# A change to a kernel

A Trainium2 kernel in Tile for eight cores. Each change is traced through the code before it is run; then its result is given, and at the end why.

## The inputs

From the reference program:

~~~python
D_MODEL = 1024
BATCH = 1
SEQ = 256
DEPTH = 2
ATTN_HEADS = 8
ATTN_HEAD_DIM = 64
ATTN_WIDTH = ATTN_HEADS * ATTN_HEAD_DIM
POOL_WINDOWS = (2, 4, 8, 16)
POOL_GROUPS = len(POOL_WINDOWS)
POOL_GROUP_DIM = 64
POOL_WIDTH = POOL_GROUPS * POOL_GROUP_DIM
SSM_GROUPS = 16
SSM_GROUP_DIM = 16
SSM_STATE = 64
SSM_WIDTH = SSM_GROUPS * SSM_GROUP_DIM
MIX_WIDTH = ATTN_WIDTH + POOL_WIDTH + SSM_WIDTH
Q_BLOCK = 128
Q_OFF = 0
K_OFF = Q_OFF + ATTN_WIDTH
V_OFF = K_OFF + ATTN_WIDTH
F_OFF = V_OFF + ATTN_WIDTH
P_OFF = F_OFF + ATTN_HEADS
S_OFF = P_OFF + POOL_WIDTH
N_IN = S_OFF + SSM_WIDTH
FFN_DIM = 2816
N_EXPERTS = 8
TOP_K = 2
EXPERT_DIM = 3584
N_DENSE = (DEPTH + 1) // 2
N_MOE = DEPTH // 2
RMS_EPS = 1e-6
DT_MIN = 1e-3
DT_MAX = 1e-1
NEG_INF = -1e30
kernel_name = "hybrid_fox_pool_s5_moe_trunk"
~~~

## The kernel

This version passes the check below. Parts that the changes do not touch are left out, as marked.

~~~python
from contextlib import ExitStack
import ml_dtypes
import numpy as np
import concourse.bass as bass
from concourse import mybir
from concourse.kernels.custom_comms.mesh import tile_mesh_alltoall_device
BF = mybir.dt.bfloat16
F16 = mybir.dt.float16
F32 = mybir.dt.float32
ACT = mybir.ActivationFunctionType
ALU = mybir.AluOpType
AX = mybir.AxisListType
# ... lines 13 to 15 left out
EPS = 1e-6
MAGIC = 12582912.0
ET = mybir.EngineType
LNEXP = "natural_log_exp_and_others"
# ... lines 20 to 40 left out
def _const_bf16():
# ... lines 42 to 47 left out
    bones = (branch[:, None] == branch[None, :]) / width[None, :]
# ... lines 49 to 66 left out
def kernel(tc, ins, outs):
# ... lines 68 to 81 left out
    ):
        def psA():
            return pp.tile([128, 512], F32, tag="pa", bufs=4, name="pa")
        def psD():
            return pp.tile([128, 512], F32, tag="pd", bufs=4, name="pd")
        def four_banks(tag):
            return [pp.tile([128, 512], F32, tag=tag, bufs=4, name="bank") for _ in range(4)]
# ... lines 89 to 93 left out
        class Carve:
            def __init__(self):
                self.t, self.off = ap.tile([128, 2944], F32, tag="S", name="scr"), 0
# ... lines 97 to 104 left out
        def bulk(dst, src):
            d = nc.sync.dma_start(out=dst, in_=src)
            if len(in_flight) >= 4:
                tc.add_manual_dep(d.ins, in_flight[-4].ins.name, SYNC, reason="few bulk loads in flight")
            if resume:
                tc.add_manual_dep(d.ins, resume.pop().ins.name, SYNC, reason="behind an exchange")
            in_flight.append(d)
        def win_pieces(w, l):
            src = ins["w_in"][l].rearrange("(k p) n -> p k n", p=128)
            yield w[:, :, 264:296], src[:, :, bass.ds(pid * 32 + 1800, 32)]
            yield w[:, :, 256:257], src[:, :, bass.ds(pid + 1536, 1)]
            for dst, off in ((128, pid * 64 + 1024), (192, (pid // 2) * 64 + 1544), (0, pid * 64), (64, pid * 64 + 512)):
                yield w[:, :, dst:dst + 64], src[:, :, bass.ds(off, 64)]
        def new_win():
            return wp.tile([128, 8, 512], BF, tag="win", name="win")
        def wout_pieces(l):
            w = big["wout"] = wp.tile([128, 8, 1024], BF, tag="wout", name="wout")
            src = ins["w_out"][l]
# ... lines 123 to 127 left out
        def ffn_pieces():
# ... lines 129 to 133 left out
            for dst, key in ((ffg, "ffn_w_gate"), (ffu, "ffn_w_up")):
                src = ins[key][0].rearrange("(k p) n -> p k n", p=128)
                for h in range(4):
                    yield dst[:, 2 * h:2 * h + 2, :], src[:, 2 * h:2 * h + 2, :]
            for k in range(2):
                yield ffd[:, k, :], ins["ffn_w_down"][0, 128 * k:128 * k + 128]
            yield ffd[0:96, 2, :], ins["ffn_w_down"][0, 256:352]
        def gu_pieces(c):
            pair = [wp.tile([128, 8, 512], BF, tag=f"{key}{c}", name=f"w{c}") for key in ("moe_w_gate", "moe_w_up")]
            wgu.append(pair)
            for w, key in zip(pair, ("moe_w_gate", "moe_w_up")):
                for e in range(2):
# ... lines 146 to 148 left out
                    src = ins[key][0, e].rearrange("(k p) n -> p k n", p=128)[:, :, lo - 1792 * e:hi - 1792 * e]
                    step = 2 if hi - lo == 512 else 4
                    for k in range(0, 8, step):
                        yield w[:, k:k + step, lo - 512 * c:hi - 512 * c], src[:, k:k + step, :]
        def wd_pieces(n, tag):
            src = ins["moe_w_down"][0].rearrange("e (k p) n -> p (e k) n", p=128)
            w = wp.tile([128, n, 1024], BF, tag=tag, name="wd")
            k0 = len(wd)
            wd.extend(w[:, k] for k in range(n))
            for k in range(n):
                yield w[:, k, :], src[:, k0 + k, :]
        def all_pieces():
# ... lines 161 to 165 left out
            yield from win_pieces(big["win1"], 1)
# ... lines 167 to 174 left out
            yield from wd_pieces(4, "win")
        queue = all_pieces()
        def pump(n, after=None):
            if after is not None:
                resume.append(nc.scalar.copy(out=tick[0:after.shape[0]], in_=after))
            for _ in range(n):
                piece = next(queue, None)
                if piece is not None:
                    bulk(*piece)
        tick = cp.tile([128, 1], F32, name="tick")
        C0 = Carve()
        hall0 = ap.tile([128, 8, 256], F16, tag="h4", bufs=2, name="hall")
        first = ExitStack()
        def open_gather(hall):
            return tc.collective(replica_groups=GROUPS, shared_outs=[hall[:, 0:4, :], hall[:, 4:8, :]], sems=2)
        cc0 = first.enter_context(open_gather(hall0))
        xraw = C0(1024, BF)[0:32, :]
        nc.sync.dma_start(out=xraw, in_=ins["x"][0])
        pid = nc.partition_id()
        cb = cp.tile([128, 768], BF, name="cb")
        nc.scalar.dma_start(out=cb[:], in_=cb_d[:, :])
        prow = cp.tile([128, 128], BF, name="prow")
        nc.vector.memset(prow[:], 0.0)
# ... lines 198 to 211 stand in the diff
        bones, ones1k = cb[:, 512:640], cb[:, 640:768]
        onesb = cb[:, 256:384]
        iota, iota1 = ci[:, 0:256], ci[:, 1:257]
        idh = cp.tile([128, 128], F16, name="idh")
        identh = idh[:]
        tab = wp.tile([128, 4096], F32, tag="tab", name="tab")
        wglu = tab[:, 0:2048].bitcast(BF).rearrange("p (l r n) -> p l r n", l=2, r=8)
        tab_at = [2048]
        def intab(n, dtype):
            w = n if dtype == F32 else n // 2
            a = tab[:, tab_at[0]:tab_at[0] + w]
            tab_at[0] += (w + 7) // 8 * 8
            assert tab_at[0] <= 4096
            return a if dtype == F32 else a.bitcast(dtype)
        braw = intab(128, BF).rearrange("p (l n h) -> p l n h", l=2, n=2)
        craw = intab(512, BF)[0:32].rearrange("p (l n h) -> p l n h", l=2, n=2)
        nc.vector.memset(braw, 0.0)
# ... lines 229 to 238 stand in the diff
        for k in range(8):
            if k % 4 == 0:
                pt = pp.tile([128, 4, 32], BF, tag="pa", bufs=4, name="ptx")
# ... lines 242 to 249 stand in the diff
            nc.tensor.transpose(ptp[:, 0:hi - lo], prow[lo:hi, :], identb[lo:hi, lo:hi])
            nc.vector.tensor_copy(out=par[:, lo:hi], in_=ptp[:, 0:hi - lo])
        def gvec(n, l):
            return par[:, n * 16 + l * 8:n * 16 + l * 8 + 8]
        nc.scalar.preload_act_table_set(LNEXP)
        load_par(0, 16)
        def stay_warm(n):
            t = psD()
            for _ in range(n):
                nc.tensor.matmul(t[:], identb, cb[:, 0:512], start=True, stop=True)
        def over_t(v):
# ... lines 261 to 267 stand in the diff
            else:
                nc.scalar.activation(out=sq[:], in_=src3, func=ACT.Square)
# ... lines 270 to 282 stand in the diff
        def prenorm_gather(n, l, n_pump):
            hall = ap.tile([128, 8, 256], F16, tag="h4", bufs=2, name="hall")
# ... lines 285 to 295 stand in the diff
                nc.vector.tensor_tensor(
                    out=h[:, ks, :], in0=t[:, ks, :], in1=r[:].unsqueeze(1).to_broadcast([128, 4, 32]), op=ALU.mult
                )
                inc.append(
                    cc.remote_dma_broadcast_einops(
                        hall[:, ks, :].rearrange("p k (r t) -> p k r t", r=8), h[:, ks, :], remote_sem=cc.sems[i], repeat="R p k t -> S p k R t"
                    )
                )
            if n_pump:
                pump(n_pump, h[:, 4, 0:1])
# ... lines 306 to 316 stand in the diff
            bulk(dst, src)
        for n, sfx in enumerate(("re", "im")):
            for g in range(2):
                nc.sync.dma_start(
                    out=craw[16 * g:16 * g + 16, :, n, 64 * g:64 * g + 64],
                    in_=ins["ssm_c_" + sfx][:, g].rearrange("l h p -> h l p"),
                )
        pump(2)
        sd = cp.tile([128, 4], BF, name="sd")
        nc.sync.dma_start(out=sd[0:32, 0:2].unsqueeze(2), in_=ins["ssm_d"].rearrange("l g (h o) -> (g h) l o", o=1))
        nc.sync.dma_start(out=sd[64:96, 2:4].unsqueeze(2), in_=ins["pool_scale"].rearrange("l (p o) -> p l o", o=1))
        apool = intab(384, F16)
        nc.sync.dma_start(out=apool, in_=cp_d[bass.ds((pid // 2) * 128, 128), :])
        pump(1)
        pw = cp.tile([64, 2, 32], BF, name="pw")
        for l in range(2):
            nc.sync.dma_start(
# ... lines 334 to 341 stand in the diff
        sv = cp.tile([128, 2, 16], F32, name="sv")
        def col(i, n=1):
            return sv[:, :, i:i + n]
        def ts(out, in0, a, b, op0, op1, eng=nc.vector):
            eng.tensor_scalar(out=out, in0=in0, scalar1=a, scalar2=b, op0=op0, op1=op1)
        are, aim = spf[:, :, 0:1], spf[:, :, 1:2]
        nc.scalar.activation(out=col(0), in_=spf[:, :, 2:3], func=ACT.Exp)
        TT(out=col(1), in0=are, in1=col(0), op=ALU.mult)
        TT(out=col(2), in0=aim, in1=col(0), op=ALU.mult)
        nc.scalar.activation(out=col(3), in_=col(1), func=ACT.Exp)
# ... lines 352 to 360 stand in the diff
        rn = [C0(512, F32).rearrange("p (n t) -> p n t", n=2), ph1[:, 1]]
        def turns(l, eng):
            for n, shift in ((0, 0.25), (1, 0.0)):
# ... lines 364 to 429 stand in the diff
            nc.gpsimd.tensor_copy(out=sdf[64:96, 2:4], in_=sd[64:96, 2:4])
            for l in range(2):
                ts(dd[:, l, :], identb[0:32, 0:32], sdf[0:32, l:l + 1], 0.0, ALU.mult, ALU.add, nc.gpsimd)
        def mixer(l, hT, win, n_pump):
            def tok(k, b):
                return hT[:, k, 128 * b:128 * (b + 1)]
            C = Carve()
            mine = ap.tile([128, 256], F16, tag="mine", name="mine")
            uT = C(256, F16)[0:32]
            p_u, p_tok, p_qk = psA(), psA(), psA()
            for ks in (range(4), range(4, 8)):
# ... lines 441 to 449 stand in the diff
                            p_tok[:, 256 * b:256 * b + 129], tok(k, b), win[:, k, 128:257], start=(k == 0 and b == 0), stop=(k == 7 and b == 1)
                        )
                if ks[0]:
                    p_bu = psD()
                    bu = p_bu[:].rearrange("p (n t) -> p n t", n=2)
# ... lines 455 to 461 stand in the diff
            fz = tokv[:, :, 128:129]
            z = ap.tile([128, 2], F32, tag="z", name="z")
            za = ap.tile([128, 2], F32, tag="za", name="za")
# ... lines 465 to 480 stand in the diff
            nc.vector.tensor_tensor(out=zs[:, 1, :], in0=z[:], in1=zh[:], op=ALU.subtract)
# ... lines 482 to 492 stand in the diff
            p_s = [psD(), psD()]
            for s in range(2):
                nc.tensor.matmul(p_s[0][:, 0:128], nlb[:, 0, s, :], tri256[:, 0:128], start=(s == 0), stop=False)
            for s in range(2):
                nc.tensor.matmul(p_s[1][:, 0:256], nlb[:, 0, s, :], tri256, start=(s == 0), stop=False)
            nc.tensor.matmul(p_s[0][:, 0:128], identb, maskb, start=False, stop=False)
            for s in range(2):
                nc.tensor.matmul(p_s[1][:, 128:256], nlb[:, 1, s, :], tri256[:, 0:128], start=False, stop=False)
# ... lines 501 to 513 stand in the diff
            spans = ((0, 128), (128, 256))
            def rowmax(b):
                lo, n = spans[b]
                nc.vector.tensor_reduce(out=st[:, b:b + 1], in_=p_s[b][:, 0:n], axis=AX.X, op=ALU.max, negate=True)
            def soft(b):
                lo, n = spans[b]
                nc.scalar.activation(
# ... lines 521 to 539 stand in the diff
                )
            p_t = psA()
            nc.tensor.matmul(p_t[:, 0:128], pr[:, 0:128], dg[:, 0, :], start=True, stop=True)
            nc.tensor.matmul(p_t[:, 128:256], pr[:, 128:256], dg[:, 1, :], start=True, stop=True)
            nc.tensor.matmul(p_t[:, 256:384], pr[:, 256:384], dg[:, 1, :], start=True, stop=True)
            pT = C(384, F16)
            nc.scalar.activation(out=pT, in_=p_t[:, 0:384], func=ACT.Copy)
            dT = C(256, F16)[0:64]
            nc.scalar.activation(out=dT, in_=p_d[0:64, 0:256], func=ACT.Copy)
            p_o = psA()
            nc.tensor.matmul(p_o[0:64, 0:256], vp[:, 0, 0:64], pT[:, 0:256], start=True, stop=False)
            nc.tensor.matmul(p_o[0:64, 128:256], vp[:, 1, 0:64], pT[:, 256:384], start=False, stop=True)
            p_y = psA()
            nc.tensor.matmul(p_y[64:96, 0:256], pw[:, l, :], dT, start=True, stop=True)
            nc.scalar.activation(out=mine[0:64, :], in_=p_o[0:64, 0:256], func=ACT.Copy)
            nc.scalar.activation(out=mine[64:96, :], in_=p_y[64:96, 0:256], func=ACT.Copy, scale=sdf[64:96, 2 + l:3 + l])
            TT(out=t1, in0=zz, in1=two(0), op=ALU.mult)
            TT(out=t2, in0=zz, in1=two(1), op=ALU.mult)
            p_ys = psD()
            ys = p_ys[96:128, 0:256]
            nc.tensor.matmul(ys, dd[:, l, :], uT, start=True, stop=False)
            nc.tensor.matmul(ys, cT[:, l, 0, :], t1[:, 0, :], start=False, stop=False)
            nc.tensor.matmul(ys, cT[:, l, 2, :], t1[:, 1, :], start=False, stop=False)
            nc.tensor.matmul(ys, cT[:, l, 1, :], t2[:, 1, :], start=False, stop=False)
            nc.tensor.matmul(ys, cT[:, l, 2, :], t2[:, 0, :], start=False, stop=True)
# ... lines 565 to 572 stand in the diff
            wout = big["wout"]
            mix = ap.tile([128, 8, 32], F16, tag="mix", name="mix")
            tile_mesh_alltoall_device(
                tc, mix[:].rearrange("p r t -> p (r t)"), mine[:], "R p (S t) -> S p (R t)", replica_groups=GROUPS
            )
            p_g = psA()
            pg = p_g[:, 0:256].rearrange("p (r t) -> p r t", r=8)
            for ro in range(8):
                nc.tensor.matmul(
                    pg[96:128, ro, :], bglu[:, l, 32 * ro:32 * ro + 32], onesb[96:97, 0:32], start=(ro == 0), stop=False
                )
            for ro in range(8):
                for r in range(8):
                    nc.tensor.matmul(
                        pg[96:128, ro, :], wglu[96:128, l, r, 32 * ro:32 * ro + 32], mix[96:128, r, :], start=False, stop=(r == 7 and ro == 7)
                    )
            mf = ap.tile([128, 8, 32], F32, tag="mf", name="mf")
            nc.vector.tensor_copy(out=mf[0:96], in_=mix[0:96])
# ... lines 591 to 600 stand in the diff
                for r_ in range(8):
                    nc.tensor.matmul(po[:, m, :], wout[:, r_, 128 * m:128 * (m + 1)], mn[:, r_, :], start=(r_ == 0), stop=(r_ == 7))
            postnorm_add(po, 1, l)
        def new_part():
            part = ap.tile([128, 2, 8, 4, 32], F16, tag="h4", bufs=2, name="part")
            return [part[:, h] for h in range(2)]
        class Halves:
            def __init__(self, rec):
                self.rec = rec.rearrange("p (h r f) -> p h r f", h=2, r=8)
                self.stack, self.inc = ExitStack(), []
                self.cc = self.stack.enter_context(tc.collective(replica_groups=GROUPS, shared_outs=[self.half(0), self.half(1)], sems=2))
            def half(self, h):
                return self.rec[:, h].rearrange("p r f -> p (r f)")
            def send(self, part):
                h = len(self.inc)
                self.inc.append(
                    self.cc.remote_dma_broadcast_einops(
                        self.half(h), part.rearrange("p s m t -> p (s m t)"), remote_sem=self.cc.sems[h], rearrange="R p (S f) -> S p (R f)"
                    )
                )
            def close(self):
                for h in range(2):
                    self.cc.wait_inc(self.cc.sems[h], self.inc[h], acquire=[self.half(h)])
                self.stack.close()
                return [self.rec[:, h] for h in range(2)]
        def sum_halves(recs):
            p_f = psA()
            for h, rec in enumerate(recs):
                for r in range(8):
                    nc.tensor.matmul(p_f[:, 128 * h:128 * (h + 1)], identb, rec[:, r, :], start=(r == 0), stop=(r == 7))
            return p_f[:, 0:256].rearrange("p (m t) -> p m t", m=8)
        params_rest()
# ... lines 633 to 640 stand in the diff
        for m, w in enumerate((128, 128, 96)):
            p_a, p_b = psA(), psA()
            for ks in (range(4), range(4, 8)):
                for p_h, wt in ((p_a, ffg), (p_b, ffu)):
                    for k in ks:
                        nc.tensor.matmul(p_h[0:w, 0:256], wt[:, k, 128 * m:128 * m + w], hT[:, k, :], start=(k == 0), stop=(k == 7))
            sg = ap.tile([128, 256], F32, tag="sg", bufs=2, name="sg")
            nc.scalar.activation(out=sg[0:w], in_=p_a[0:w, 0:256], func=ACT.Silu)
            nc.vector.tensor_tensor(out=hid[0:w, m, :], in0=sg[0:w], in1=p_b[0:w, 0:256], op=ALU.mult)
        nc.scalar.preload_act_table_set(LNEXP)
        part = new_part()
        for m in range(8):
# ... lines 653 to 655 left out
            src = p_c[:, 0:256].rearrange("p (s t) -> p s t", s=8)
            if m % 2 == 0:
                nc.scalar.activation(out=part[m // 4][:, :, m % 4, :], in_=src, func=ACT.Copy)
            else:
                nc.vector.tensor_copy(out=part[m // 4][:, :, m % 4, :], in_=src)
            if m % 4 == 3:
                halves.send(part[m // 4])
        pump(7, part[1][:, 0, 3, 0:1])
        stay_warm(6)
        postnorm_add(sum_halves(halves.close()), 3, 0)
# ... lines 666 to 672 stand in the diff
        htok = ap.tile([128, 2, 1024], BF, tag="h4", bufs=2, name="htok")
        p_l = psD()
        lg = ap.tile([128, 2, 10], F32, tag="lg", name="lg")
        for h in range(2):
            for b in range(2):
                for k in range(4 * h, 4 * h + 4):
                    nc.tensor.matmul(
                        p_l[:, 10 * b:10 * b + 10], hT[:, k, 128 * b:128 * (b + 1)], router[:, k, :], start=(k == 0 and b == 0), stop=(k == 7 and b == 1)
# ... lines 681 to 683 left out
            for b in range(2):
                p_h = pp.tile([128, 4, 128], F16, tag="pd", bufs=4, name="p_h")
                for k in range(4):
                    nc.tensor.transpose(p_h[:, k, :], hT[:, 4 * h + k, 128 * b:128 * (b + 1)], identh)
                nc.scalar.activation(
                    out=htok[:, b, 512 * h:512 * (h + 1)].rearrange("p (k n) -> p k n", k=4), in_=p_h[:], func=ACT.Copy
                )
        top = ap.tile([128, 2, 8], F32, tag="top", name="top")
        tmp = ap.tile([128, 2, 2, 8], F32, tag="tmp", name="tmp")
# ... lines 693 to 695 left out
        gateh = ap.tile([128, 2, 2], F16, tag="gateh", name="gateh")
        l8 = lg[:, :, 0:8].unsqueeze(2).to_broadcast([128, 2, 2, 8])
        le8 = lg[:, :, 8:10].unsqueeze(3).to_broadcast([128, 2, 2, 8])
        lower = core[:, 0:16].rearrange("p (e j) -> p e j", e=2).unsqueeze(1).to_broadcast([128, 2, 2, 8])
        TT(out=tmp[:], in0=l8, in1=le8, op=ALU.is_equal)
        TT(out=ge[:], in0=l8, in1=le8, op=ALU.is_gt)
        TT(out=tmp[:], in0=tmp[:], in1=lower, op=ALU.mult)
        nc.vector.max(out=top[:, 0, :], in_=lg[:, 0, 0:8])
        TT(out=tmp[:], in0=tmp[:], in1=ge[:], op=ALU.add)
        nc.vector.max(out=top[:, 1, :], in_=lg[:, 1, 0:8])
        nc.vector.tensor_reduce(out=rank[:], in_=tmp[:].rearrange("p b e j -> p (b e) j"), axis=AX.X, op=ALU.add)
        selh = ap.tile([128, 4], F16, tag="selh", name="selh")
        ts(selh[:], rank[:], 1.5, 0.0, ALU.is_lt, ALU.add)
        p_p = psD()
        for b in range(2):
            nc.tensor.matmul(p_p[:, 4:6], onesb, selh[:, 2 * b:2 * b + 2], start=(b == 0), stop=(b == 1))
        nc.tensor.matmul(p_p[:, 0:4], tri256[:, 0:128], selh[:], start=True, stop=False)
        nc.tensor.matmul(p_p[:, 2:4], onesb, selh[:, 0:2], start=False, stop=True)
        stay_warm(2)
        off = ap.tile([128, 4], F32, tag="off", name="off")
        ts(off[:], selh[:], -1000.0, 1000.0, ALU.mult, ALU.add)
        pos = ap.tile([128, 4], F32, tag="pos", name="pos")
        cnt = ap.tile([128, 4], mybir.dt.int32, tag="cnt", name="cnt")
        TT(out=pos[:], in0=p_p[:, 0:4], in1=off[:], op=ALU.add)
        ts(cnt[:, 0:2], p_p[:, 4:6], 1.0, 0.0, ALU.max, ALU.add)
        sel = ap.tile([128, 2, 2, 256], BF, tag="sel", name="sel")
        def select(e, b):
            ts(sel[:, e, b, :], iota1, pos[:, 2 * b + e:2 * b + e + 1], 0.0, ALU.is_equal, ALU.add)
# ... lines 724 to 726 left out
        ts(high[:], cnt[:, 0:2], 128.5, 255.0, ALU.is_gt, ALU.mult)
        ts(cnt[:, 2:4], high[:], 1.0, 0.0, ALU.add, ALU.add)
# ... lines 729 to 741 left out
        S = Carve()
# ... lines 743 to 778 left out
        def spread(m):
            if m in (1, 2):
                select(1, m - 1)
            elif m == 3:
# ... lines 783 to 786 left out
                ts(gateh[:], gate[:, :, 0:2], 0.5, 0.5, ALU.mult, ALU.add)
# ... lines 788 to 793 left out
            elif m in (14, 16):
                e = (m - 14) // 2
                pt = dn[2 * e][:, 0:256].bitcast(BF).rearrange("p (j t) -> p j t", j=2)
                for j in range(2):
                    for b in range(2):
                        nc.tensor.transpose(pt[:, j, 128 * b:128 * (b + 1)], sel[:, e, b, 128 * j:128 * (j + 1)], identb)
# ... lines 800 to 810 left out
        yT = wp.tile([128, 2, 2, 1024], F16, tag="moe_w_gate1", name="yT")
        part = new_part()
        rec = wp.tile([128, 2048], F16, tag="moe_w_up1", name="rec")
        halves = Halves(rec[:])
        def turn(e, m0):
            pt = pp.tile([128, 2, 256], F16, tag="pa", bufs=4, name="pt")
# ... lines 817 to 819 left out
            for j in range(2):
                ts(yT[:, e, j, 128 * m0:128 * m0 + 256], pt[:, j, :], gcol[:, 2 * e + j:2 * e + j + 1], 0.0, ALU.mult, ALU.add)
        def scatter(m0):
# ... lines 823 to 829 left out
            nc.scalar.activation(
                out=part[m0 // 4][:, :, m0 % 4:m0 % 4 + 2, :].rearrange("p s m t -> p m s t"),
                in_=p_c[:].rearrange("p (m s t) -> p m s t", m=2, s=8),
                func=ACT.Copy,
# ... lines 834 to 836 left out
        for e in range(2):
            for m in range(8):
# ... lines 839 to 841 left out
                (nc.vector.tensor_copy if m % 2 else nc.scalar.copy)(out=y[e][:, m, :], in_=o)
                if m % 2 == 0 and m > 0:
                    turn(e, m - 2)
                elif e == 1 and m > 1:
                    scatter(m - 3)
# ... lines 847 to 853 stand in the diff
        oall = [wp.tile([32, 8, 512], BF, tag=t, name="oall") for t in ("wout", "win")]
        with tc.collective(replica_groups=GROUPS, shared_outs=[t[:] for t in oall], sems=2) as cc:
            inc = []
            for h in range(2):
                p_o = pp.tile([128, 512], BF, tag="pa", bufs=4, name="p_o")
                for k in range(4):
                    nc.tensor.transpose(p_o[0:32, 128 * k:128 * (k + 1)], xo[:, 4 * h + k, :], identb)
                (nc.scalar.copy if h else nc.vector.tensor_copy)(out=ob[:, h, :], in_=p_o[0:32, :])
                inc.append(cc.remote_dma_broadcast_einops(oall[h][:], ob[:, h, :], remote_sem=cc.sems[h], repeat="R p f -> S p R f"))
            for h in range(2):
                cc.wait_inc(cc.sems[h], inc[h], acquire=[oall[h][:]])
                nc.sync.dma_start(out=out[0].rearrange("(r p) f -> p r f", p=32)[:, :, 512 * h:512 * (h + 1)], in_=oall[h][:])
~~~

## The check

Each version is built for the chip and then run in the instruction-level simulator with its race detector on. The run must end, and the outputs must be finite and agree with the reference within bounds. A version can fail by a data race, a semaphore race, a deadlock, NaN or inf, wrong values, a read of memory that it has not written, or a refusal by the build. The simulator fills memory that was never written with NaN and refuses most reads of bytes that still belong to an earlier tile. Tile gives a tile its slot at its first write; tiles of one tag take their slots in the order in which the code first writes them, while other ready work may be reordered; a deadlock over slots is found when the kernel is built.

## Change 1, to the kernel above

~~~diff
--- before.py
+++ after.py
@@ -198,14 +198,11 @@
         nc.scalar.dma_start(out=prow[0:16, :], in_=ins["norm_mix_pre"].rearrange("l (k p) -> (l k) p", p=128))
         sp = cp.tile([128, 2, 4], BF, name="sp")
         for g in range(2):
-            nc.gpsimd.dma_start(out=sp[64 * g:64 * g + 64, :, 2:3], in_=ins["ssm_log_dt"][:, g:g + 1].partition_broadcast(64))
-        nc.gpsimd.dma_start(out=sp[:, :, 3:4], in_=ins["b_forget"][:, :].partition_broadcast(128))
+            nc.scalar.dma_start(out=sp[64 * g:64 * g + 64, :, 2:3], in_=ins["ssm_log_dt"][:, g:g + 1].partition_broadcast(64))
+        nc.scalar.dma_start(out=sp[:, :, 3:4], in_=ins["b_forget"][:, :].partition_broadcast(128))
         win = new_win()
         for n, key in enumerate(("ssm_a_re", "ssm_a_im")):
             nc.sync.dma_start(out=sp[:, :, n:n + 1], in_=ins[key].rearrange("l g (p o) -> (g p) l o", o=1))
-        win0 = list(win_pieces(win, 0))
-        for dst, src in win0[:4]:
-            nc.sync.dma_start(out=dst, in_=src)
         ci = cp.tile([128, 264], F32, name="ci")
         nc.scalar.dma_start(out=ci[:], in_=ci_d[:, :])
         identb, tri256, maskb = cb[:, 0:128], cb[:, 128:384], cb[:, 384:512]
@@ -229,10 +226,13 @@
         nc.vector.memset(craw, 0.0)
         for n, sfx in enumerate(("re", "im")):
             for g in range(2):
-                nc.gpsimd.dma_start(
+                nc.sync.dma_start(
                     out=braw[64 * g:64 * g + 64, :, n, 16 * g:16 * g + 16],
                     in_=ins["ssm_b_" + sfx][:, g].rearrange("l p h -> p l h"),
                 )
+        win0 = list(win_pieces(win, 0))
+        for dst, src in win0[:4]:
+            nc.sync.dma_start(out=dst, in_=src)
         core = cp.tile([128, 16], F32, name="core")
         nc.sync.dma_start(out=core[:], in_=ce_d[bass.ds(pid * 128, 128), :])
         xT = ap.tile([128, 8, 32], F32, name="xT")
@@ -242,8 +242,6 @@
             nc.tensor.transpose(pt[:, k % 4, :], xraw[:, 128 * k:128 * (k + 1)], identb[0:32, 0:32])
             if k % 4 == 3:
                 nc.vector.tensor_copy(out=xT[:, k - 3:k + 1, :], in_=pt[:])
-        epst = cp.tile([128, 1], F32, name="epst")
-        nc.vector.memset(epst[:], EPS)
         par = cp.tile([128, 128], F32, name="par")
         def load_par(lo, hi):
             ptp = pp.tile([128, 128], BF, tag="pa", bufs=4, name="ptp")
@@ -261,7 +259,7 @@
             return v.unsqueeze(2).to_broadcast([v.shape[0], 8, 32])
         def over_k(v):
             return v.unsqueeze(1).to_broadcast([v.shape[0], 8, 32])
-        def rstd_of(src3, lhsT, on_vector=False):
+        def sums_of(src3, lhsT, on_vector=False):
             sq = ap.tile([128, 8, 32], BF, tag="sq", bufs=2, name="sq")
             if on_vector:
                 nc.vector.tensor_tensor(out=sq[:], in0=src3, in1=src3, op=ALU.mult)
@@ -270,13 +268,20 @@
             ss = psA()
             for k in range(8):
                 nc.tensor.matmul(ss[:, 0:32], lhsT, sq[:, k, :], start=(k == 0), stop=(k == 7))
-            r = ap.tile([128, 32], F32, tag="rstd", bufs=2, name="rstd")
-            nc.scalar.activation(out=r[:], in_=ss[:, 0:32], func=ACT.Ln, bias=epst[:, 0:1])
-            nc.scalar.activation(out=r[:], in_=r[:], func=ACT.Exp, scale=-0.5)
-            return r
-        def scaled(src3, g, r, dtype, name):
+            return ss
+        def weighted(src3, g):
             t = ap.tile([128, 8, 32], F32, tag="xg", bufs=1, name="xg")
             nc.vector.tensor_tensor(out=t[:], in0=src3, in1=over_t(g), op=ALU.mult)
+            return t
+        def rstd_of(ss):
+            r = ap.tile([128, 32], F32, tag="rstd", bufs=2, name="rstd")
+            nc.vector.tensor_scalar(out=r[:], in0=ss[:, 0:32], scalar1=EPS, scalar2=-0.5, op0=ALU.add, op1=ALU.pow)
+            return r
+        def normed(src3, g, lhsT, dtype, name, on_vector=False, warm=0):
+            ss = sums_of(src3, lhsT, on_vector)
+            t = weighted(src3, g)
+            stay_warm(warm)
+            r = rstd_of(ss)
             o = ap.tile([128, 8, 32], dtype, tag=name, bufs=1, name=name)
             nc.vector.tensor_tensor(out=o[:], in0=t[:], in1=over_k(r[:]), op=ALU.mult)
             return o
@@ -285,11 +290,11 @@
             with open_gather(hall) as cc:
                 send_gather(cc, hall, n, l, n_pump)
             return hall[:]
-        def send_gather(cc, hall, n, l, n_pump=0):
-            r = rstd_of(xT[:], ones1k)
-            stay_warm(10)
-            t = ap.tile([128, 8, 32], F32, tag="xg", bufs=1, name="xg")
-            nc.vector.tensor_tensor(out=t[:], in0=xT[:], in1=over_t(gvec(n, l)), op=ALU.mult)
+        def send_gather(cc, hall, n, l, n_pump=0, warm=10):
+            ss = sums_of(xT[:], ones1k)
+            t = weighted(xT[:], gvec(n, l))
+            stay_warm(warm)
+            r = rstd_of(ss)
             h = ap.tile([128, 8, 32], F16, tag="hown", bufs=1, name="hown")
             inc = []
             for i, ks in enumerate((slice(0, 4), slice(4, 8))):
@@ -306,11 +311,9 @@
             for i, ks in enumerate((slice(0, 4), slice(4, 8))):
                 cc.wait_inc(cc.sems[i], inc[i], acquire=[hall[:, ks, :]])
         def postnorm_add(f3, n, l, dst=None):
-            r = rstd_of(f3, ones1k)
-            stay_warm(4)
-            t = scaled(f3, gvec(n, l), r, F32, "mf")
+            t = normed(f3, gvec(n, l), ones1k, F32, "mf", warm=4)
             nc.vector.tensor_tensor(out=xT[:] if dst is None else dst, in0=xT[:], in1=t[:], op=ALU.add)
-        send_gather(cc0, hall0, 0, 0, -1)
+        send_gather(cc0, hall0, 0, 0, -1, 4)
         first.close()
         hT = hall0[:]
         for dst, src in win0[4:]:
@@ -334,8 +337,24 @@
                 out=pw[:, l, :],
                 in_=ins["pool_w"][l].rearrange("g c d -> (g c) d")[bass.ds((pid // 2) * 64, 64), bass.ds((pid % 2) * 32, 32)],
             )
-        pump(16)
+        for n, key in ((1, "norm_mix_post"), (2, "norm_ffn_pre"), (3, "norm_ffn_post")):
+            nc.sync.dma_start(out=prow[n * 16:(n + 1) * 16, :], in_=ins[key].rearrange("l (k p) -> (l k) p", p=128))
+        pump(2)
+        for l in range(2):
+            nc.sync.dma_start(out=wglu[96:128, l], in_=ins["ssm_w_glu"][l].rearrange("(r p) n -> p r n", p=32))
+        for key, off, w in (("branch_norm_attn", 0, 64), ("branch_norm_pool", 64, 32), ("branch_norm_ssm", 96, 32)):
+            nc.sync.dma_start(out=prow[64:80, off:off + w], in_=ins[key].rearrange("l (r p) -> (l r) p", p=w))
+        pump(2)
+        bglu = intab(512, BF)[96:97].rearrange("p (l n) -> p l n", l=2)
+        nc.sync.dma_start(out=bglu, in_=ins["ssm_b_glu"][:, :].unsqueeze(0))
+        router = cp.tile([128, 8, 10], BF, name="router")
+        nc.sync.dma_start(out=router[:, :, 0:8], in_=ins["moe_router"][0].rearrange("(k p) e -> p k e", p=128))
+        nc.sync.dma_start(
+            out=router[:, :, 8:10], in_=ins["moe_router"][0].rearrange("(k p) e -> p k e", p=128)[:, :, bass.ds(pid // 2 * 2, 2)]
+        )
+        pump(12)
         TT = nc.vector.tensor_tensor
+        PT = nc.gpsimd.tensor_tensor
         spf = cp.tile([128, 2, 4], F32, name="spf")
         nc.vector.tensor_copy(out=spf[:], in_=sp[:])
         cs = intab(1024, F16).rearrange("p (l n t) -> p l n t", l=2, n=2)
@@ -352,9 +371,6 @@
         ts(col(2), col(2), float(1.0 / (2 * np.pi)), 0.0, ALU.mult, ALU.add)
         ts(col(4), col(2), MAGIC, MAGIC, ALU.add, ALU.subtract)
         TT(out=col(2), in0=col(2), in1=col(4), op=ALU.subtract)
-        ts(col(11), col(2), 0.25, 0.0, ALU.add, ALU.add)
-        ts(col(12), col(11), MAGIC, MAGIC, ALU.add, ALU.subtract)
-        TT(out=col(11), in0=col(11), in1=col(12), op=ALU.subtract)
         two_pi = float(2 * np.pi * (1 - 1e-6))
         ph1 = wp.tile([128, 2, 2, 256], F32, tag="moe_w_gate6", name="ph1")
         ph = [C0(512, F32).rearrange("p (n t) -> p n t", n=2), ph1[:, 0]]
@@ -364,66 +380,52 @@
                 ts(ph[l][:, n, :], iota, sv[:, l, 2:3], shift, ALU.mult, ALU.add, eng)
             ts(rn[l], ph[l], MAGIC, MAGIC, ALU.add, ALU.subtract, eng)
             eng.tensor_tensor(out=ph[l], in0=ph[l], in1=rn[l], op=ALU.subtract)
+        ts(col(11), col(2), 0.25, 0.0, ALU.add, ALU.add, nc.gpsimd)
+        ts(col(12), col(11), MAGIC, MAGIC, ALU.add, ALU.subtract, nc.gpsimd)
+        PT(out=col(11), in0=col(11), in1=col(12), op=ALU.subtract)
         turns(0, nc.vector)
         turns(1, nc.gpsimd)
-        for n, key in ((1, "norm_mix_post"), (2, "norm_ffn_pre"), (3, "norm_ffn_post")):
-            nc.gpsimd.dma_start(out=prow[n * 16:(n + 1) * 16, :], in_=ins[key].rearrange("l (k p) -> (l k) p", p=128))
-        for l in range(2):
-            nc.gpsimd.dma_start(out=wglu[96:128, l], in_=ins["ssm_w_glu"][l].rearrange("(r p) n -> p r n", p=32))
-        for key, off, w in (("branch_norm_attn", 0, 64), ("branch_norm_pool", 64, 32), ("branch_norm_ssm", 96, 32)):
-            nc.gpsimd.dma_start(out=prow[64:80, off:off + w], in_=ins[key].rearrange("l (r p) -> (l r) p", p=w))
-        bglu = intab(512, BF)[96:97].rearrange("p (l n) -> p l n", l=2)
-        nc.gpsimd.dma_start(out=bglu, in_=ins["ssm_b_glu"][:, :].unsqueeze(0))
-        router = cp.tile([128, 8, 10], BF, name="router")
-        nc.gpsimd.dma_start(out=router[:, :, 0:8], in_=ins["moe_router"][0].rearrange("(k p) e -> p k e", p=128))
-        nc.gpsimd.dma_start(
-            out=router[:, :, 8:10], in_=ins["moe_router"][0].rearrange("(k p) e -> p k e", p=128)[:, :, bass.ds(pid // 2 * 2, 2)]
-        )
         nc.scalar.activation(out=col(13), in_=col(11), func=ACT.Sin, scale=two_pi)
         nc.scalar.activation(out=col(14), in_=col(2), func=ACT.Sin, scale=two_pi)
         nc.scalar.activation(out=cs[:, 0], in_=ph[0], func=ACT.Sin, scale=two_pi)
         nc.scalar.preload_act_table_set(LNEXP)
-        def table_rest():
-            TT(out=col(5), in0=col(3), in1=col(13), op=ALU.mult)
-            TT(out=col(6), in0=col(3), in1=col(14), op=ALU.mult)
-            TT(out=col(7), in0=are, in1=are, op=ALU.mult)
-            TT(out=col(8), in0=aim, in1=aim, op=ALU.mult)
-            ts(col(5), col(5), -1.0, 0.0, ALU.add, ALU.add)
-            TT(out=col(7), in0=col(7), in1=col(8), op=ALU.add)
-            TT(out=col(9), in0=col(6), in1=aim, op=ALU.mult)
-            TT(out=col(8), in0=col(5), in1=are, op=ALU.mult)
-            nc.vector.reciprocal(out=col(7), in_=col(7))
-            TT(out=col(10), in0=col(5), in1=aim, op=ALU.mult)
-            TT(out=col(8), in0=col(8), in1=col(9), op=ALU.add)
-            TT(out=col(9), in0=col(6), in1=are, op=ALU.mult)
-            TT(out=col(8), in0=col(8), in1=col(7), op=ALU.mult)
-            TT(out=col(9), in0=col(9), in1=col(10), op=ALU.subtract)
-            TT(out=col(9), in0=col(9), in1=col(7), op=ALU.mult)
-        ptcs = {}
-        def turn_c(l):
-            ptcs[l] = pp.tile([128, 2, 32], BF, tag="pd", bufs=4, name="ptc")
+        PT(out=col(5), in0=col(3), in1=col(13), op=ALU.mult)
+        PT(out=col(6), in0=col(3), in1=col(14), op=ALU.mult)
+        PT(out=col(7), in0=are, in1=are, op=ALU.mult)
+        PT(out=col(8), in0=aim, in1=aim, op=ALU.mult)
+        ts(col(5), col(5), -1.0, 0.0, ALU.add, ALU.add, nc.gpsimd)
+        PT(out=col(7), in0=col(7), in1=col(8), op=ALU.add)
+        PT(out=col(9), in0=col(6), in1=aim, op=ALU.mult)
+        PT(out=col(8), in0=col(5), in1=are, op=ALU.mult)
+        ts(col(7), col(7), -1.0, 0.0, ALU.pow, ALU.add, nc.gpsimd)
+        PT(out=col(10), in0=col(5), in1=aim, op=ALU.mult)
+        PT(out=col(8), in0=col(8), in1=col(9), op=ALU.add)
+        PT(out=col(9), in0=col(6), in1=are, op=ALU.mult)
+        PT(out=col(8), in0=col(8), in1=col(7), op=ALU.mult)
+        PT(out=col(9), in0=col(9), in1=col(10), op=ALU.subtract)
+        PT(out=col(9), in0=col(9), in1=col(7), op=ALU.mult)
+        ctmp = intab(128, F32).rearrange("p (l n h) -> p l n h", l=2, n=2)
+        cc2 = C0(128, F32).rearrange("p (l n h) -> p l n h", l=2, n=2)
+        def scaled_c():
+            cr = sv[:, :, 8:9].to_broadcast([128, 2, 32])
+            cim = sv[:, :, 9:10].to_broadcast([128, 2, 32])
             for n in range(2):
-                nc.tensor.transpose(ptcs[l][:, n, :], craw[:, l, n, :], identb[0:32, 0:32])
-        def scaled_c(l):
-            ptc = ptcs[l]
-            cr, cim = sv[:, l, 8:9], sv[:, l, 9:10]
-            tmp = ctmp[:, l]
+                PT(out=ctmp[:, :, n, :], in0=cc2[:, :, 1 - n, :], in1=cim, op=ALU.mult)
             for n in range(2):
-                ts(tmp[:, n, :], ptc[:, 1 - n, :], cim, 0.0, ALU.mult, ALU.add)
-            nc.vector.scalar_tensor_tensor(out=cT[:, l, 0, :], in0=ptc[:, 0, :], scalar=cr, in1=tmp[:, 0, :], op0=ALU.mult, op1=ALU.subtract)
-            nc.vector.scalar_tensor_tensor(out=cT[:, l, 1, :], in0=ptc[:, 1, :], scalar=cr, in1=tmp[:, 1, :], op0=ALU.mult, op1=ALU.add)
-            ts(cT[:, l, 2, :], cT[:, l, 1, :], -1.0, 0.0, ALU.mult, ALU.add)
-            ts(cT[:, l, 1, :], cT[:, l, 0, :], -1.0, 0.0, ALU.mult, ALU.add)
-        ctmp = intab(128, F32).rearrange("p (l n h) -> p l n h", l=2, n=2)
+                PT(out=cc2[:, :, n, :], in0=cc2[:, :, n, :], in1=cr, op=ALU.mult)
+            PT(out=cT[:, :, 0, :], in0=cc2[:, :, 0, :], in1=ctmp[:, :, 0, :], op=ALU.subtract)
+            PT(out=cc2[:, :, 1, :], in0=cc2[:, :, 1, :], in1=ctmp[:, :, 1, :], op=ALU.add)
+            ts(cT[:, :, 2, :], cc2[:, :, 1, :], -1.0, 0.0, ALU.mult, ALU.add, nc.gpsimd)
+            ts(cT[:, :, 1, :], cT[:, :, 0, :], -1.0, 0.0, ALU.mult, ALU.add, nc.gpsimd)
         bT = intab(512, BF)[0:32].rearrange("p (l n h) -> p l n h", l=2, n=2)
         cT = intab(192, F16).rearrange("p (l n h) -> p l n h", l=2, n=3)
         dd = cp.tile([32, 2, 32], BF, name="dd")
         sdf = cp.tile([128, 4], F32, name="sdf")
+        ptb = pp.tile([32, 4, 128], BF, tag="pa", bufs=4, name="ptb")
         for l in range(2):
-            ptb = pp.tile([32, 2, 128], BF, tag="pa", bufs=4, name="ptb")
             for n in range(2):
-                nc.tensor.transpose(ptb[:, n, :], braw[:, l, n, :], identb)
-            nc.vector.tensor_copy(out=bT[:, l], in_=ptb)
+                nc.tensor.transpose(ptb[:, 2 * l + n, :], braw[:, l, n, :], identb)
+        nc.vector.tensor_copy(out=bT, in_=ptb[:].rearrange("p (l n) h -> p l n h", l=2))
         nc.gpsimd.tensor_copy(out=idh[:], in_=identb)
         def params_rest():
             nc.gpsimd.tensor_copy(out=sdf[0:32, 0:2], in_=sd[0:32, 0:2])
@@ -441,9 +443,7 @@
                 for k in ks:
                     nc.tensor.matmul(p_u[0:32, 0:256], win[:, k, 264:296], hT[:, k, :], start=(k == 0), stop=(k == 7))
                 if ks[0]:
-                    nc.vector.tensor_copy(out=uT, in_=p_u[0:32, 0:256])
-                    if l == 0:
-                        table_rest()
+                    nc.scalar.copy(out=uT, in_=p_u[0:32, 0:256])
                 for b in range(2):
                     for k in ks:
                         nc.tensor.matmul(
@@ -455,7 +455,9 @@
                     for n in range(2):
                         nc.tensor.matmul(bu[:, n, :], bT[:, l, n, :], uT, start=True, stop=True)
                     if l == 0:
-                        turn_c(0)
+                        ptc = pp.tile([128, 4, 32], BF, tag="pd", bufs=4, name="ptc")
+                        for i in range(4):
+                            nc.tensor.transpose(ptc[:, i, :], craw[:, i // 2, i % 2, :], identb[0:32, 0:32])
                 for k in ks:
                     nc.tensor.matmul(p_qk[:, 0:256], win[:, k, 0:128], hT[:, k, :], start=(k == 0), stop=(k == 7))
             tokv = p_tok[:].rearrange("p (b n) -> p b n", b=2)
@@ -465,16 +467,28 @@
             zz3 = z[:].unsqueeze(2)
             za3 = za[:].unsqueeze(2)
             bf = spf[:, l, 3:4]
+            buh = C(512, F16).rearrange("p (n t) -> p n t", n=2)
+            vp = C(256, F16).rearrange("p (b n) -> p b n", b=2)
+            qT = C(256, F16)[0:64]
+            kT = C(256, F16)[0:64]
+            t1 = C(512, F16).rearrange("p (n t) -> p n t", n=2)
+            t2 = C(512, F16).rearrange("p (n t) -> p n t", n=2)
+            zz = C(512, F16).rearrange("p (n t) -> p n t", n=2)
+            def two(n):
+                return cs[:, l, n, :].unsqueeze(1).to_broadcast([128, 2, 256])
             nc.scalar.activation(out=za3, in_=fz, func=ACT.Abs, bias=bf)
             ts(zz3, fz, bf, -1.0, ALU.add, ALU.mult)
             nc.scalar.activation(out=za[:], in_=za[:], func=ACT.Exp, scale=-1.0)
+            nc.scalar.activation(out=buh, in_=bu, func=ACT.Copy)
             nc.scalar.activation(out=za[:], in_=za[:], func=ACT.Ln, bias=1.0)
-            vp = C(256, F16).rearrange("p (b n) -> p b n", b=2)
+            nc.scalar.activation(out=qT, in_=p_qk[0:64, 0:256], func=ACT.Copy, scale=0.125)
+            nc.scalar.copy(out=kT, in_=p_qk[64:128, 0:256])
             nc.scalar.activation(out=vp, in_=tokv[:, :, 0:128], func=ACT.Copy)
-            buh = C(512, F16).rearrange("p (n t) -> p n t", n=2)
-            nc.scalar.activation(out=buh, in_=bu, func=ACT.Copy)
+            if l == 0:
+                nc.scalar.copy(out=cc2, in_=ptc[:].rearrange("p (l n) h -> p l n h", l=2))
             zs = ap.tile([128, 2, 2], F32, tag="zs", name="zs")
             zh = ap.tile([128, 2], F16, tag="zh", name="zh")
+            TT(out=t1, in0=buh, in1=two(0), op=ALU.mult)
             nc.vector.scalar_tensor_tensor(out=z[:], in0=z[:], scalar=0.0, in1=za[:], op0=ALU.max, op1=ALU.add)
             nc.vector.tensor_copy(out=zh[:], in_=z[:])
             nc.vector.tensor_copy(out=zs[:, 0, :], in_=zh[:])
@@ -482,11 +496,10 @@
             nlb = C(512, F16).rearrange("p (b s n) -> p b s n", b=2, s=2)
             for b in range(2):
                 for s in range(2):
-                    ts(nlb[:, b, s, :], onesb, zs[:, s, b:b + 1], 0.0, ALU.mult, ALU.add)
-            qT = C(256, F16)[0:64]
-            kT = C(256, F16)[0:64]
-            nc.scalar.activation(out=qT, in_=p_qk[0:64, 0:256], func=ACT.Copy, scale=0.125)
-            nc.vector.tensor_copy(out=kT, in_=p_qk[64:128, 0:256])
+                    ts(nlb[:, b, s, :], onesb, zs[:, s, b:b + 1], 0.0, ALU.mult, ALU.add, nc.gpsimd if s else nc.vector)
+            if l == 0:
+                scaled_c()
+            TT(out=t2, in0=buh, in1=two(1), op=ALU.mult)
             p_d = psA()
             nc.tensor.matmul(p_d[0:64, 0:256], vp[:, 0, 64:128], apool[:, 0:256], start=True, stop=False)
             nc.tensor.matmul(p_d[0:64, 128:256], vp[:, 1, 64:128], apool[:, 256:384], start=False, stop=True)
@@ -501,13 +514,6 @@
             nc.tensor.matmul(p_s[1][:, 128:256], identb, maskb, start=False, stop=False)
             nc.tensor.matmul(p_s[0][:, 0:128], qT[:, 0:128], kT[:, 0:128], start=False, stop=True)
             nc.tensor.matmul(p_s[1][:, 0:256], qT[:, 128:256], kT, start=False, stop=True)
-            if l == 0:
-                scaled_c(0)
-            t1 = C(512, F16).rearrange("p (n t) -> p n t", n=2)
-            t2 = C(512, F16).rearrange("p (n t) -> p n t", n=2)
-            zz = C(512, F16).rearrange("p (n t) -> p n t", n=2)
-            def two(n):
-                return cs[:, l, n, :].unsqueeze(1).to_broadcast([128, 2, 256])
             pr = C(384, F16)
             st = ap.tile([128, 6], F32, tag="st", name="st")
             dg = C(256, F16).rearrange("p (b n) -> p b n", b=2)
@@ -521,19 +527,17 @@
                     out=pr[:, lo:lo + n], in_=p_s[b][:, 0:n], func=ACT.Exp, bias=st[:, b:b + 1], accum_out=st[:, 2 + b:3 + b]
                 )
             def diag(b):
-                nc.vector.reciprocal(out=st[:, 4 + b:5 + b], in_=st[:, 2 + b:3 + b])
-                ts(dg[:, b, :], identb, st[:, 4 + b:5 + b], 0.0, ALU.mult, ALU.add)
-            TT(out=t1, in0=buh, in1=two(0), op=ALU.mult)
-            TT(out=t2, in0=buh, in1=two(1), op=ALU.mult)
+                ts(dg[:, b, :], identb, st[:, 2 + b:3 + b], 0.0, ALU.divide, ALU.add, nc.gpsimd)
+            TT(out=t1[:, 0, :], in0=t1[:, 0, :], in1=t2[:, 1, :], op=ALU.add)
             rowmax(0)
             rowmax(1)
+            TT(out=t1[:, 1, :], in0=t1[:, 1, :], in1=t2[:, 0, :], op=ALU.subtract)
             soft(0)
             soft(1)
             nc.scalar.preload_act_table_set("gelu_apprx_tanh_and_others")
-            TT(out=t1[:, 0, :], in0=t1[:, 0, :], in1=t2[:, 1, :], op=ALU.add)
-            TT(out=t1[:, 1, :], in0=t1[:, 1, :], in1=t2[:, 0, :], op=ALU.subtract)
             diag(0)
             diag(1)
+            stay_warm(4)
             for n in range(2):
                 nc.vector.tensor_tensor_scan(
                     out=zz[:, n, :], data0=sv[:, l, 3:4].to_broadcast([128, 256]), data1=t1[:, n, :], initial=0.0, op0=ALU.mult, op1=ALU.add
@@ -565,8 +569,6 @@
             nc.scalar.activation(out=mine[96:128, :], in_=ys, func=ACT.Gelu_apprx_tanh)
             pump(n_pump, mine[96:128, 0:1])
             if l == 0:
-                turn_c(1)
-                scaled_c(1)
                 load_par(0, 32)
                 load_par(32, 64)
                 load_par(64, 96)
@@ -591,10 +593,11 @@
             gz = C(256, F32)[96:128].rearrange("p (r t) -> p r t", r=8)
             ts(mf[96:128], mix[96:128], 0.5, 0.0, ALU.mult, ALU.add)
             nc.scalar.activation(out=gz, in_=pg[96:128], func=ACT.Tanh, scale=0.5)
-            nc.scalar.preload_act_table_set(LNEXP)
+            nc.scalar.preload_act_table_set("silu_and_others")
+            if l == 0:
+                nc.scalar.activation(out=cs[:, 1], in_=ph[1], func=ACT.Sin, scale=two_pi)
             nc.vector.scalar_tensor_tensor(out=mf[96:128], in0=gz, scalar=1.0, in1=mf[96:128], op0=ALU.add, op1=ALU.mult)
-            r = rstd_of(mf[:], bones, True)
-            mn = scaled(mf[:], par[:, 64 + 8 * l:72 + 8 * l], r, F16, "mn")
+            mn = normed(mf[:], par[:, 64 + 8 * l:72 + 8 * l], bones, F16, "mn", True)
             p_x = psA()
             po = p_x[:, 0:256].rearrange("p (m t) -> p m t", m=8)
             for m in range(8):
@@ -633,8 +636,6 @@
         mixer(0, hT, win, 11)
         hT = prenorm_gather(2, 0, 11)
         ffg, ffu, ffd = big["ffn"]
-        nc.scalar.preload_act_table_set("silu_and_others")
-        nc.scalar.activation(out=cs[:, 1], in_=ph[1], func=ACT.Sin, scale=two_pi)
         S = Carve()
         hid = S(768, F16).rearrange("p (m t) -> p m t", m=3)
         halves = Halves(S(2048, F16))
@@ -666,7 +667,6 @@
         hT = prenorm_gather(0, 1, 14)
         mixer(1, hT, big["win1"], 15)
         hT = prenorm_gather(2, 1, 100)
-        nc.scalar.preload_act_table_set("silu_and_others")
         gu = four_banks("pa")
         for t in gu:
             clear(t, nc.vector)
@@ -847,7 +847,6 @@
             turn(e, 6)
         scatter(6)
         stay_warm(6)
-        nc.scalar.preload_act_table_set(LNEXP)
         xo = ap.tile([128, 8, 32], BF, tag="xo", name="xo")
         postnorm_add(sum_halves(halves.close()), 3, 1, xo[:])
         ob = Carve()(1024, BF)[0:32, :].rearrange("p (h f) -> p h f", h=2)
~~~

### Trace

1. The hunks, in order.
 - Setup loads: `sp` and `braw` loads leave `nc.gpsimd` for `nc.scalar`/`nc.sync`; `win0` issues later.
 - `epst` goes; `rstd_of` is split into `sums_of`, `weighted`, `rstd_of(ss)` and `normed`; rstd becomes `add, pow` on the vector engine.
 - `send_gather` and `postnorm_add` use these, with a `warm` count; only the first `send_gather` changes it, from 10 to 4.
 - The `prow`, `wglu`, `bglu` and `router` loads move to the sync queue between pumps.
 - Columns 5 to 12 of `sv` go to `nc.gpsimd` (`PT`, and `ts` with `nc.gpsimd`).
 - `turn_c`/`scaled_c(l)` become one `ptc` (tag `pd`), a new `cc2` from `C0` (tag `S`), and one gpsimd `scaled_c()`.
 - `ptb` becomes one `[32, 4, 128]` tile, tag `pa`.
 - Mixer: `uT` and `kT` by scalar; `buh`, `vp`, `qT`, `kT`, `t1`, `t2`, `zz` carved earlier; half of `nlb` and all of `dg` on gpsimd; a `stay_warm(4)`.
 - Activation-set preloads move; `cs[:, 1]` moves into the mixer.

2. Queue changes. Does any moved load cast? A cast needs the gpsimd queue. The printed `ssm_a_*` and `ssm_c_*` loads already put inputs of this family into BF tiles from `nc.sync`; the declared dtypes of `b_forget` and `ssm_log_dt` are not printed, so that part rests on their being BF. `prow` is zeroed by `nc.vector.memset(prow[:], 0.0)` before its loads, and `load_par(32, 64)` still follows them. The pump total is 2+1+2+2+12 = 19, as 2+1+16 was.

3. Table space: 2048 + braw 64 + craw 256 + apool 192 + bglu 256 + cs 512 + ctmp 128 + bT 256 + cT 96 = 3808, below the asserted 4096. `bglu` is carved before `cs` now, which only shifts addresses.

4. Norm: `(ss + EPS) ** -0.5` replaces exp(-0.5 ln(ss + eps)). It is one PSUM input and an SBUF output on the vector engine. In `normed`, `warm=0` makes `stay_warm(0)` call `psD()` and write nothing; a slot comes at the first write, so that tile takes none.

5. `sv` arithmetic: col 11 is still col 2 + 0.25 less its rounding. `ts(col(7), col(7), -1.0, 0.0, ALU.pow, ALU.add, nc.gpsimd)` is the reciprocal. All operands are SBUF columns, so gpsimd touches no PSUM. The Trainium skill does not say which ALU ops gpsimd accepts; nothing printed refuses `pow` or `divide`.

6. C scaling: `ctmp[n] = c[1-n] * cim`, then `cc2[n] *= cr`. So cT0 = c0·cr − c1·cim, cT2 = −(c1·cr + c0·cim), cT1 = −cT0. These match the removed formulas for both layers. `ptc` is indexed 2l+n and `cc2` views it as `(l n)`: consistent. `ptb` uses 4·128 BF = 1024 bytes, half a bank, with index 2l+n matching `bT`.

7. Where does `cc2` live? `cc2 = C0(128, F32)...` is a slice of the first `Carve` tile, `ap.tile([128, 2944], F32, tag="S", name="scr")`. Size: xraw 512 + ph 512 + rn 512 + cc2 128 = 1664 words, inside 2944. But its accesses, `nc.scalar.copy(out=cc2, in_=ptc...)` and `scaled_c()`, stand inside `mixer(0)`, after `C = Carve()` has made a second tile of tag `S`. Before the change, the last access to `C0` was the Sin reading `ph[0]`, before the mixer; `ph[1]`, which is read later, lies in the separate `ph1`. So `C0`'s life now extends into the mixer.

8. How many slots has tag `S`? The call passes no `bufs`, and the pool's line is left out. Tags of the same pool that need two say so: `tag="h4", bufs=2`, `tag="sq", bufs=2`, `tag="rstd", bufs=2`, `tag="sg", bufs=2`. That reads as a default of one. `ph1` agrees: `ph[1]` and `rn[1]` need 1024 words more, and 1536 + 1024 = 2560 would have fitted in `C0`; yet they were borrowed from `moe_w_gate6`, as a one-slot tag requires for `ph[1]`, read after mixer 0 starts. Space also weighs that way: seven gate/up pairs are 112 KiB, `wout` and `tab` 16 KiB each, and one `S` is already 11.5 KiB.

9. Follow one slot. The mixer's first write to its `S` tile is `nc.scalar.copy(out=uT, in_=p_u[0:32, 0:256])`. It takes the slot only once `C0` is released, which depends on all of `C0`'s accessors, including `scaled_c()`'s reads of `cc2`.

10. Can `cc2` finish early by reordering? Its data needs are `ptc`, then `cr`, `cim` and `ctmp`; none of these reads `uT`. By these data needs alone, the scalar copy to `cc2` and the gpsimd work could overtake `uT`. The transposes into `ptc` need only `craw`, `identb` and a `pd` slot, so on data alone the cycle is open.

11. The tag closes it. `p_bu = psD()` is tag `pd`, and its first write is `nc.tensor.matmul(bu[:, n, :], bT[:, l, n, :], uT, ...)`, which reads `uT`. `ptc` is tag `pd` too, and the code first writes it just after. Tiles of one tag are first written in code order, so `ptc` cannot go ahead of `p_bu`. The chain: `uT` waits for `C0`'s slot; `C0` waits for `scaled_c()`; that waits for the `cc2` copy; that for `ptc`; that for `p_bu`'s first write; that for `uT`. It does not depend on timing. The four `pd` buffers do not help: the order of first writes binds, not lack of a bank.

12. Would the old version meet this? There `scaled_c(l)` read `ptcs[l]` from PSUM and wrote `ctmp` and `cT`, both in `tab`; nothing in `C0` was touched after `uT`. The cycle is new.

13. Remaining mixer places. Carved words: 128 + 256 + 4·128 less one (vp, qT, kT = 384) + 768 + 256 + 192 + 128 + 192 + 128 + 256 is corrected here to 128+256+384+768+256+192+128+192+128+256 = 2688, within 2944. `dg = identb / sum` gives 1/sum on the diagonal. `t1` and `t2` combine as before. The added `stay_warm(4)` is the fifth `pd` tile and takes `p_bu`'s bank after `buh` has read it.

14. Activation sets: Tanh precedes the silu preload, Sin and Silu ran under that set already, and no Ln or Exp is left between there and the next `LNEXP` preload. The tail now needs neither.

15. Weighing. Values and operands close, apart from ALU ops on gpsimd that no line decides. The one finding is the slot cycle through `cc2` in `C0`; with one `S` slot it is certain and met at build, and only an unseen default of two slots would release it. The forecast is a deadlock over tile slots.

Verdict before the run: it deadlocks (chance of passing: 17 in 100).

### Result

The version was refused by the build.

~~~text
AssertionError: tensor_scalar on nc.gpsimd: op0=pow and op1=add must each be one of bypass, add, subtract, mult, max, min, is_equal, is_gt, is_ge, is_le, is_lt, the Pool engine's TENSOR_SCALAR op set (neuron-cc: NCC_IXCG966 "Instruction engine check failed (Pool)"; a bit-vector op pair is a Vector-engine-only form there, NCC_IBIR766). not_equal and the bit-vector ops run on nc.vector.tensor_scalar; divide, pow, mod and abs_max on neither engine's tensor_scalar
~~~

## Trying a fix

The message refuses `pow` in a Pool `tensor_scalar`. Its `op0=pow`, `op1=add` are the added `ts(col(7), col(7), -1.0, 0.0, ALU.pow, ALU.add, nc.gpsimd)`. Its last clause bars `divide` and `pow` on the vector engine too, so `diag`'s `ALU.divide` and `rstd_of`'s `op1=ALU.pow` are the same slip, although `rstd_of` is called earlier and was not the line named. Two reciprocals on `nc.vector` cure the first two, and `dg`'s multiply stays on `nc.gpsimd`. The root goes back to Ln and Exp with `epst`, so the preloads and the second Sin return to where LNEXP serves it. The slot cycle of steps 7 to 11 also stands, likely with one `S` slot. `cc2` moves to `tab`, beside `ctmp`, which ends the late use of `C0`.

~~~diff
--- before.py
+++ after.py
@@ -243,4 +243,6 @@
             if k % 4 == 3:
                 nc.vector.tensor_copy(out=xT[:, k - 3:k + 1, :], in_=pt[:])
+        epst = cp.tile([128, 1], F32, name="epst")
+        nc.vector.memset(epst[:], EPS)
         par = cp.tile([128, 128], F32, name="par")
         def load_par(lo, hi):
@@ -276,5 +278,6 @@
         def rstd_of(ss):
             r = ap.tile([128, 32], F32, tag="rstd", bufs=2, name="rstd")
-            nc.vector.tensor_scalar(out=r[:], in0=ss[:, 0:32], scalar1=EPS, scalar2=-0.5, op0=ALU.add, op1=ALU.pow)
+            nc.scalar.activation(out=r[:], in_=ss[:, 0:32], func=ACT.Ln, bias=epst[:, 0:1])
+            nc.scalar.activation(out=r[:], in_=r[:], func=ACT.Exp, scale=-0.5)
             return r
         def normed(src3, g, lhsT, dtype, name, on_vector=False, warm=0):
@@ -398,5 +401,5 @@
         PT(out=col(9), in0=col(6), in1=aim, op=ALU.mult)
         PT(out=col(8), in0=col(5), in1=are, op=ALU.mult)
-        ts(col(7), col(7), -1.0, 0.0, ALU.pow, ALU.add, nc.gpsimd)
+        nc.vector.reciprocal(out=col(7), in_=col(7))
         PT(out=col(10), in0=col(5), in1=aim, op=ALU.mult)
         PT(out=col(8), in0=col(8), in1=col(9), op=ALU.add)
@@ -406,5 +409,5 @@
         PT(out=col(9), in0=col(9), in1=col(7), op=ALU.mult)
         ctmp = intab(128, F32).rearrange("p (l n h) -> p l n h", l=2, n=2)
-        cc2 = C0(128, F32).rearrange("p (l n h) -> p l n h", l=2, n=2)
+        cc2 = intab(128, F32).rearrange("p (l n h) -> p l n h", l=2, n=2)
         def scaled_c():
             cr = sv[:, :, 8:9].to_broadcast([128, 2, 32])
@@ -528,5 +531,6 @@
                 )
             def diag(b):
-                ts(dg[:, b, :], identb, st[:, 2 + b:3 + b], 0.0, ALU.divide, ALU.add, nc.gpsimd)
+                nc.vector.reciprocal(out=st[:, 4 + b:5 + b], in_=st[:, 2 + b:3 + b])
+                ts(dg[:, b, :], identb, st[:, 4 + b:5 + b], 0.0, ALU.mult, ALU.add, nc.gpsimd)
             TT(out=t1[:, 0, :], in0=t1[:, 0, :], in1=t2[:, 1, :], op=ALU.add)
             rowmax(0)
@@ -594,7 +598,5 @@
             ts(mf[96:128], mix[96:128], 0.5, 0.0, ALU.mult, ALU.add)
             nc.scalar.activation(out=gz, in_=pg[96:128], func=ACT.Tanh, scale=0.5)
-            nc.scalar.preload_act_table_set("silu_and_others")
-            if l == 0:
-                nc.scalar.activation(out=cs[:, 1], in_=ph[1], func=ACT.Sin, scale=two_pi)
+            nc.scalar.preload_act_table_set(LNEXP)
             nc.vector.scalar_tensor_tensor(out=mf[96:128], in0=gz, scalar=1.0, in1=mf[96:128], op0=ALU.add, op1=ALU.mult)
             mn = normed(mf[:], par[:, 64 + 8 * l:72 + 8 * l], bones, F16, "mn", True)
@@ -637,4 +639,6 @@
         hT = prenorm_gather(2, 0, 11)
         ffg, ffu, ffd = big["ffn"]
+        nc.scalar.preload_act_table_set("silu_and_others")
+        nc.scalar.activation(out=cs[:, 1], in_=ph[1], func=ACT.Sin, scale=two_pi)
         S = Carve()
         hid = S(768, F16).rearrange("p (m t) -> p m t", m=3)
@@ -668,4 +672,5 @@
         mixer(1, hT, big["win1"], 15)
         hT = prenorm_gather(2, 1, 100)
+        nc.scalar.preload_act_table_set("silu_and_others")
         gu = four_banks("pa")
         for t in gu:
@@ -848,4 +853,5 @@
         scatter(6)
         stay_warm(6)
+        nc.scalar.preload_act_table_set(LNEXP)
         xo = ap.tile([128, 8, 32], BF, tag="xo", name="xo")
         postnorm_add(sum_halves(halves.close()), 3, 1, xo[:])
~~~

No printed `tensor_scalar` then holds `pow` or `divide`. The `tab` total rises from 3808 to 3936 words, below 4096, and the last use of `C0` is again before the mixer, so `uT` can take its slot. Ln, Exp and both reciprocals are the forms that passed before. What remains is what the refusal may have hidden: the loads moved to other queues, the Pool arithmetic, and the never-written tile of `stay_warm(0)`. None shows a fault, so a pass is more likely than not. Chance of passing: 77 in 100.

The patched version passed the check.

The pass confirms the patched version as a whole; it was not run on a chip. The patch cures the fault for the check. It gives up rstd on the vector engine, the Pool reciprocal of `col(7)`, the divide in `diag`, the moved preloads, the Sin inside the mixer and the place of `cc2` in `C0`. No run tested the `rstd_of` or `cc2` hunk alone, so neither the vector refusal nor the slot cycle is proven.

## Why change 1 failed

The message states the rule: each op of a Pool `tensor_scalar` must be in the listed set, and `pow` is not in it. Before the change these lines used `nc.vector.reciprocal`, then a mult in `diag`, and Ln with Exp for the root. The vector form in `rstd_of` is issued earlier, by `send_gather(cc0, ...)`, yet was not the one reported; the message does not explain this, and no run showed its refusal.

On a chip. The build refuses this version, so no program exists and nothing reaches a chip.

The trace in hindsight. Step 5 stood on the faulty line and closed it with "nothing printed refuses `pow` or `divide`". It checked the memory of the operands and let the ops pass because no rule was found. Step 15 named those ops as undecided, yet counted the slot cycle as the one finding and forecast a deadlock, which is not what the build reported. Step 4 accepted pow on `nc.vector` in the same way, and step 13 took `dg = identb / sum` as sound.

The diff gave a warning: two working `nc.vector.reciprocal` lines were replaced by pow and divide on gpsimd, while the printed gpsimd `ts` calls of the kernel before the change, in `params_rest` and through `turns(1, nc.gpsimd)`, use only mult, add and subtract. With the Pool op set known, the line decides the case.

The slot cycle of steps 7 to 11 is neither shown nor refuted by the runs: the first build stopped at the assertion, and the patched version cannot have it, since its `cc2` lies in `tab`. It also rests on step 8, which infers one `S` slot rather than reading it. Step 13's "fifth `pd` tile" holds for layer 0 only; layer 1 has no `ptc`.

To carry over. When a change moves arithmetic to `nc.gpsimd` or replaces a reciprocal by pow or divide in `tensor_scalar`, check each op against the set that instruction accepts on that engine; SBUF operands alone do not make it legal.
